# A change to a kernel

A Trainium2 kernel in Tile for eight cores. Each change is traced through the code before it is run; then its result is given, and at the end why.

## The inputs

From the reference program:

~~~python
D_MODEL = 1024
BATCH = 1
SEQ = 256
DEPTH = 1
NORM_EPS = 1e-5
ATT_HEAD_DIM = 128
ATT_HEADS_PER_GROUP = 4
DILATED_GROUPS = ((128, 1), (512, 4), (2048, 16))
N_ATT_GROUPS = len(DILATED_GROUPS)
N_ATT_HEADS = N_ATT_GROUPS * ATT_HEADS_PER_GROUP
ATT_OUT_WIDTH = ATT_HEADS_PER_GROUP * ATT_HEAD_DIM
REL_BUCKETS = 32
REL_MAX_DIST = 2048
RET_HEADS = 4
RET_DK = 128
RET_DV = 256
RET_CHUNK = 128
ROPE_BASE = 10000.0
PROJ_SPLITS = (
    N_ATT_HEADS * ATT_HEAD_DIM, N_ATT_HEADS * ATT_HEAD_DIM, N_ATT_HEADS * ATT_HEAD_DIM,
    RET_HEADS * RET_DK, RET_HEADS * RET_DK,
    RET_HEADS * RET_DV, RET_HEADS * RET_DV,
    D_MODEL, D_MODEL,
)
PROJ_WIDTH = sum(PROJ_SPLITS)
PROJ_OFFSETS = tuple(int(v) for v in np.cumsum(PROJ_SPLITS)[:-1])
N_EXPERTS = 32
TOP_K = 4
D_EXPERT = 1024
SWIGLU_LIMIT = 7.0
SWIGLU_ALPHA = 1.702
MOE_BLOCK = 256
kernel_name = "hybrid_dilated_retention_moe_block"
_drawn_inputs = setup_float32
def setup_float32(seed: int = 0) -> dict:
    key = jax.random.key(0)
    ks = jax.random.split(key, 16)
    D = D_MODEL
    nrm = jax.random.normal
    ret_w = RET_HEADS * RET_DV
    return {
        "x": nrm(ks[0], (BATCH, SEQ, D), jnp.float32),
        "norm_mix_g": 1.0 + 0.02 * nrm(ks[1], (DEPTH, D), jnp.float32),
        "w_in": nrm(ks[2], (DEPTH, D, PROJ_WIDTH), jnp.float32) * D ** -0.5,
        "rel_bias": 0.5 * nrm(ks[3], (REL_BUCKETS, N_ATT_HEADS), jnp.float32),
        "w_att_branch": nrm(ks[4], (DEPTH, ATT_OUT_WIDTH, D), jnp.float32) * ATT_OUT_WIDTH ** -0.5,
        "w_ret_branch": nrm(ks[5], (DEPTH, ret_w, D), jnp.float32) * ret_w ** -0.5,
        "w_out": nrm(ks[6], (DEPTH, D, D), jnp.float32) * D ** -0.5,
        "norm_ffn_g": 1.0 + 0.02 * nrm(ks[7], (DEPTH, D), jnp.float32),
        "w_router": nrm(ks[8], (DEPTH, D, N_EXPERTS), jnp.float32) * D ** -0.5,
        "b_router": 0.01 * nrm(ks[9], (DEPTH, N_EXPERTS), jnp.float32),
        "w1": nrm(ks[10], (DEPTH, N_EXPERTS, D, 2 * D_EXPERT), jnp.float32) * D ** -0.5,
        "b1": 0.01 * nrm(ks[11], (DEPTH, N_EXPERTS, 2 * D_EXPERT), jnp.float32),
        "w2": nrm(ks[12], (DEPTH, N_EXPERTS, D_EXPERT, D), jnp.float32) * D_EXPERT ** -0.5,
        "b2": 0.01 * nrm(ks[13], (DEPTH, N_EXPERTS, D), jnp.float32),
        "norm_final_g": 1.0 + 0.02 * nrm(ks[14], (D,), jnp.float32),
    }
def setup_float32(seed=0):
    import zlib
    import numpy as np
    out = dict(_drawn_inputs(seed))
    spreads = {}
    factors = {'b1': 8.0, 'b2': 8.0, 'norm_final_g': 2.874}
    for name, (base, spread) in spreads.items():
        noise = np.random.default_rng([zlib.crc32(name.encode()), seed]).standard_normal(out[name].shape)
        drawn = base * np.exp(spread * noise) if base else spread * noise
        out[name] = jnp.asarray(drawn.astype(out[name].dtype))
    for name, factor in factors.items():
        out[name] = (out[name] * factor).astype(out[name].dtype)
    return out
def setup_inputs():
    return {k: jnp.asarray(v).astype(jnp.bfloat16) for k, v in setup_float32(0).items()}
~~~

## The kernel

This version passes the check below. Parts that the changes do not touch are left out, as marked.

~~~python
import math
from contextlib import ExitStack
import ml_dtypes
import numpy as np
import concourse.bass as bass
import concourse.tile as tile
from concourse import mybir
from concourse.libnrt import PhysicalAddress
from concourse.replica_groups import get_dma_mask_from_physical, logical_to_physical_core_id
F32 = mybir.dt.float32
BF = mybir.dt.bfloat16
ALU = mybir.AluOpType
ACTF = mybir.ActivationFunctionType
AX = mybir.AxisListType
GROUPS = [list(range(8))]
CORES = ("core_a", "core_b", "hbm")
CAP = 64
NA, NB = 5, 4
DEPTH = 4
EPS = 1e-5
def input_shard_spec():
    return {
        "w1": (None, CORES, None, None),
        "b1": (None, CORES, None),
        "w2": (None, CORES, None, None),
        "b2": (None, CORES, None),
    }
def _t5_bucket(d):
    d_f = np.maximum(d, 1).astype(np.float32)
    large = 16 + (np.log(d_f / np.float32(16)) / np.float32(math.log(2048 / 16)) * np.float32(16)).astype(np.int32)
    large = np.minimum(large, 31)
    return np.where(d < 16, d, large)
def _constants():
    n = np.arange(384)
    dist = 255 - n
# ... lines 36 to 47 left out
def kernel(tc, ins, outs):
# ... lines 49 to 54 left out
    u_dram = nc.dram_tensor("u_scratch", [3, 384], BF)
# ... lines 56 to 58 left out
    V, S, G, T = nc.vector, nc.scalar, nc.gpsimd, nc.tensor
    NOSYNC = mybir.DependencyInfo(mybir.DependencyClass.NoSync, mybir.DependencyReason.DATA)
    SYNC = mybir.DependencyInfo(mybir.DependencyClass.Sync, mybir.DependencyReason.SCHED_ONLY)
    with ExitStack() as outer:
        keep = outer.enter_context(tc.tile_pool(name="keep", bufs=1))
        ring_a = outer.enter_context(tc.tile_pool(name="ring_a", bufs=NA))
        left = ExitStack()
        right = ExitStack()
        p0 = outer.enter_context(tc.tile_pool(name="p0", bufs=1))
        p1 = left.enter_context(tc.tile_pool(name="p1", bufs=1))
        pj = right.enter_context(tc.tile_pool(name="pj", bufs=1, side="right"))
        work = right.enter_context(tc.tile_pool(name="work", bufs=1, side="right"))
        xt = p1.tile([128, 2, 1024], BF, name="xt")
        xv = x_d[0].rearrange("(t p) d -> p t d", p=128)
        nc.sync.dma_start(out=xt[:], in_=xv)
        pid = nc.partition_id()
        odd = pid % 2
        j = pid // 2
        wdmas = []
        def chain(d):
            if len(wdmas) >= DEPTH:
                tc.add_manual_dep(d.ins, wdmas[-DEPTH].ins.name, SYNC, reason="stream depth")
            wdmas.append(d)
        def wdma(out_ap, in_ap, **kw):
            chain(nc.sync.dma_start(out=out_ap, in_=in_ap, **kw))
        grow = pj.tile([1, 1024], BF, name="grow")
        S.dma_start(out=grow[:], in_=ins["norm_mix_g"][0:1, :])
        onehot = pj.tile([35, 384], BF, name="onehot")
        S.dma_start(out=onehot[:], in_=c_onehot[:, :])
        rel3 = pj.tile([35, 3], BF, name="rel3")
        rv4 = ins["rel_bias"].rearrange("b (g h) -> b g h", g=3)
        G.dma_start(out=rel3[0:32, :].unsqueeze(2), in_=rv4[:, :, bass.ds(j, 1)])
        lgt = pj.tile([128, 1], F32, name="lgt")
        G.dma_start(out=lgt[:], in_=c_lg[:, bass.ds(j, 1)].partition_broadcast(128))
        vec = pj.tile([72, 128], BF, name="vec")
        G.dma_start(out=vec[64:72, :], in_=ins["norm_ffn_g"][0].rearrange("(k p) -> k p", p=128))
        G.dma_start(out=vec[0:64, :], in_=ins["b1"][0].rearrange("e (m p) -> (e m) p", p=128))
        wr = p1.tile([128, 32], BF, name="wr")
        G.dma_start(out=wr[:], in_=ins["w_router"][0][bass.ds(pid * 128, 128), :])
        wrk = pj.tile([128, 8, 32], BF, name="wrk")
        G.dma_start(out=wrk[:], in_=ins["w_router"][0].rearrange("(p k) n -> p k n", k=8))
        gk = pj.tile([128, 8], BF, name="gk")
        G.dma_start(out=gk[:], in_=ins["norm_ffn_g"][0].rearrange("(p k) -> p k", k=8))
        rope = pj.tile([128, 2, 2, 64], F32, name="rope")
        G.dma_start(out=rope[:], in_=c_rope[:, :, :].rearrange("(t p) s f -> p t s f", p=128), cond=(odd == 1))
        win = pj.tile([128, 8, 1152], BF, name="win")
        wv = w_in.rearrange("(k p) n -> p k n", p=128)
        par = j % 2
        pair_off = par * 1024 + (j // 2) * 256
        for b, ro in enumerate((0, 5632, 6656)):
            dst = win[:, :, b * 256 : (b + 1) * 256]
            if b == 0:
                nc.sync.dma_start(out=dst, in_=wv[:, :, bass.ds(pair_off, 256)], cond=(odd == 0))
            else:
                off = b * 1536 + pair_off + odd * (ro - b * 1536) + odd * j * 256 - odd * pair_off
                wdma(dst, wv[:, :, bass.ds(off, 256)])
        for b in range(3):
            nc.sync.dma_start(
                out=win[:, :, 768 + b * 128 : 768 + (b + 1) * 128],
                in_=wv[:, :, bass.ds(b * 1536 + 512 + j * 128, 128)],
                cond=(odd == 0),
            )
        for i in range(2):
            nc.sync.dma_start(
                out=win[:, :, i * 128 : (i + 1) * 128],
                in_=wv[:, :, bass.ds(4608 + 512 * i + j * 128, 128)],
                cond=(odd == 1),
            )
        wg = pj.tile([128, 8, 256], BF, name="wg")
        for i in range(2):
            wdma(
                wg[:, :, i * 128 : (i + 1) * 128], wv[:, :, bass.ds(7680 + 1024 * i + pid * 128, 128)]
            )
        wba = pj.tile([128, 1024], BF, name="wba")
        wbr = pj.tile([128, 2, 1024], BF, name="wbr")
        nc.sync.dma_start(out=wba[:], in_=ins["w_att_branch"][0][bass.ds(j * 128, 128), :], cond=(odd == 0))
        nc.sync.dma_start(
            out=wbr[:],
            in_=ins["w_ret_branch"][0][bass.ds(j * 256, 256), :].rearrange("(a p) n -> p a n", p=128),
            cond=(odd == 1),
        )
        wout = p1.tile([128, 8, 128], BF, name="wout")
        wor = pj.tile([128, 1024], BF, name="wor")
        wdma(wor[:], ins["w_out"][0][bass.ds(pid * 128, 128), :])
        wdma(wout[:], ins["w_out"][0].rearrange("(k p) n -> p k n", p=128)[:, :, bass.ds(pid * 128, 128)])
        xo = p1.tile([128, 2, 128], BF, name="xo")
        br = p1.tile([128, 32], BF, name="br")
        b2t = keep.tile([4, 1024], BF, name="b2t")
        gfin = keep.tile([128, 128], BF, name="gfin")
        wtiles = []
        rings = [ring_a]
        def load_w(n):
            e, r = divmod(n, 3)
            t = rings[-1].tile([128, 8192], BF, name="wt", tag="wt")
            if r < 2:
                v = t[:].rearrange("p (k h n) -> p k h n", k=8, h=2)
                src = w1[e].rearrange("(k p) (h n) -> p k h n", p=128, h=2)
                for kk in range(4):
                    k2 = slice(2 * kk, 2 * kk + 2)
                    for h in range(2):
                        wdma(v[:, k2, h, :], src[:, k2, h, r * 512 : (r + 1) * 512])
            else:
                v = t[:].rearrange("p (k n) -> p k n", k=8)
                src = w2[e].rearrange("(k p) n -> p k n", p=128)
                if e < 3:
                    for kk in range(8):
                        wdma(v[:, kk, :], src[:, kk, :])
                else:
                    for q in range(4):
                        f = slice(q * 256, (q + 1) * 256)
# ... lines 169 to 171 left out
        ident = keep.tile([128, 128], BF, name="ident")
        anti = pj.tile([128, 128], BF, name="anti")
        ltri = p1.tile([128, 128], BF, name="ltri")
        identf = keep.tile([128, 128], F32, name="identf")
        ones = keep.tile([128, 128], BF, name="ones")
# ... lines 177 to 179 left out
        mhalf = keep.tile([128, 2], F32, name="mhalf")
        V.memset(mhalf[:], -0.5)
        lnscale = pj.tile([128, 1], F32, name="lnscale")
        V.memset(lnscale[:], float(-0.5 * math.log(128.0)))
        warm = pj.tile([128, 1], F32, name="warm")
        S.activation(warm[:], lnscale[:], ACTF.Exp)
        vpid = nc.vector.partition_id()
        def rsqrt_eps(dst, mean):
            V.tensor_scalar(dst, mean, EPS, None, ALU.add)
            return G.tensor_tensor(dst, dst, mhalf[:], ALU.pow)
        outer_cc = ExitStack()
        gT = keep.tile([4, 2, 128], BF, name="gT")
        PgT = keep.tile([128, 2, 256], BF, name="PgT")
        xg = keep.tile([128, 8, 4 * CAP], BF, name="xg")
        vecT = keep.tile([128, 72], F32, name="vecT")
        pos = keep.tile([128, 2, 4], F32, name="pos")
        go = keep.tile([128, 2, 4], F32, name="go")
        gob = keep.tile([128, 2, 4], BF, name="gob")
        P = keep.tile([128, 2, 4, CAP], BF, name="P")
        count = keep.tile([128, 1], mybir.dt.int32, name="count")
        x2o = keep.tile([128, 2, 128], F32, name="x2o")
        iota64 = p1.tile([128, CAP], F32, name="iota64")
        with tc.psum_pool(name="ps", bufs=1) as ps:
            ssq = pj.tile([128, 2], F32, name="ssq")
            h = pj.tile([128, 2, 1024], BF, name="h")
            pay1 = p0.tile([128, 8, 256], F32, name="pay1")
            got1 = p0.tile([128, 8, 256], F32, name="got1")
            xgm = pay1[:].rearrange("p (t a) f -> p t (a f)", t=2)
            hl = pj.tile([128, 2, 1024], BF, name="hl")
            junk = hl[:, 0, :]
            gBs = []
            for hh in range(2):
                gb = ps.tile([128, 512], F32, name="gB", tag="a", bufs=3)
# ... lines 213 to 222 left out
            rs1 = pj.tile([128, 2], F32, name="rs1")
# ... lines 224 to 226 left out
            tpv = ps.tile([128, 72], BF, name="tpv", tag="tp", bufs=2)
            T.transpose(tpv[:], vec[:], ident[:72, :72])
            V.tensor_copy(vecT[:], tpv[:])
            hT = pj.tile([128, 8, 256], BF, name="hT")
            for k in range(8):
                tp = ps.tile([128, 2, 128], BF, name="tp", tag="tp", bufs=2)
# ... lines 233 to 235 left out
                if k % 2 == 0:
                    S.copy(hT[:, k, :], tpf)
                else:
                    V.tensor_copy(hT[:, k, :], tpf)
            G.affine_select(anti[:], ones[:], [[1, 128]], ALU.is_equal, 0.0, base=-127, channel_multiplier=1)
            V.tensor_copy(rel3[32:35, :], ident[32:35, 32:35])
            vpar = (vpid // 2) % 2
            relp = pj.tile([35, 3], BF, name="relp")
            V.tensor_copy(relp[:, 0:1], rel3[:, bass.ds(vpar * 2, 1)])
            V.tensor_copy(relp[:, 1:2], rel3[:, 1:2])
            V.tensor_copy(relp[:, 2:3], rel3[:, bass.ds(2 - vpar * 2, 1)])
            ups = ps.tile([3, 384], F32, name="ups", tag="a", bufs=3)
            T.matmul(ups[:], relp[:], onehot[:], start=True, stop=True)
            ub = pj.tile([3, 384], BF, name="ub")
            V.tensor_copy(ub[:], ups[:])
            G.dma_start(out=u_dram[:, :], in_=ub[:])
            tz = pj.tile([128, 3, 256], BF, name="tz")
            G.dma_start(out=tz[:], in_=bass.AP(u_dram, 0, [[1, 128], [384, 3], [1, 256]]), cond=(odd == 0))
            ij = got1[:, 0:2, :]
            G.iota(ij, [[-128, 2], [1, 256]], base=0, channel_multiplier=-1, allow_small_or_imprecise_dtypes=True)
            dec = pj.tile([128, 2, 256], F32, name="dec")
            S.activation(dec[:], ij, ACTF.Exp, bias=lnscale[:], scale=lgt[:])
            G.affine_select(dec[:], dec[:], [[-128, 2], [1, 256]], ALU.is_ge, 0.0, base=0, channel_multiplier=-1)
            G.affine_select(ltri[:], ones[:], [[1, 128]], ALU.is_gt, 0.0, base=0, channel_multiplier=-1)
            G.iota(iota64[:], [[1, CAP]], base=0, channel_multiplier=0, allow_small_or_imprecise_dtypes=True)
            V.tensor_copy(xo[:], xt[:, :, bass.ds(vpid * 128, 128)])
            G.dma_start(out=br[:], in_=ins["b_router"][0:1, :].partition_broadcast(128))
            G.dma_start(out=b2t[:], in_=ins["b2"][0])
            G.dma_start(
                out=gfin[:],
                in_=ins["norm_final_g"]
                .rearrange("(a d) -> a d", a=1)[:, bass.ds(pid * 128, 128)]
                .partition_broadcast(128),
            )
            for n in range(NA):
                load_w(n)
            weff = p1.tile([128, 32], F32, name="weff")
            xoT = p1.tile([128, 256], F32, name="xoT")
            wrf = p1.tile([128, 32], F32, name="wrf")
            sgate = pj.tile([128, 2, 256], F32, name="sgate")
            def side_work(q):
                gwr = q.tile([128, 8, 32], F32, name="gwr")
                V.tensor_tensor(gwr[:], wrk[:], gk[:].unsqueeze(2).to_broadcast([128, 8, 32]), ALU.mult)
                ghl = q.tile([128, 8, 2, 32], BF, name="ghl")
                V.tensor_copy(ghl[:, :, 0, :], gwr[:])
                V.tensor_tensor(ghl[:, :, 1, :], gwr[:], ghl[:, :, 0, :], ALU.subtract)
                worT = q.tile([128, 8, 128], BF, name="worT")
                for k2 in range(4):
                    tp = ps.tile([128, 2, 128], BF, name="tpw", tag="tp", bufs=2)
                    for i in range(2):
                        T.transpose(tp[:, i, :], wor[:].rearrange("p (n k) -> p k n", k=8)[:, 2 * k2 + i, :], ident[:])
                    S.copy(worT[:, 2 * k2 : 2 * k2 + 2, :], tp[:])
                pwe = ps.tile([128, 64], F32, name="pwe", tag="a", bufs=3)
                for k in range(8):
                    T.matmul(
                        pwe[:], worT[:, k, :], ghl[:, k, :, :].rearrange("p a n -> p (a n)"), start=k == 0, stop=k == 7
                    )
                V.tensor_copy(weff[:], pwe[:, 0:32])
                V.tensor_tensor(weff[:], weff[:], pwe[:, 32:64], ALU.add)
                tp = ps.tile([128, 2, 128], BF, name="tpx", tag="tp", bufs=2)
                for t in range(2):
                    T.transpose(tp[:, t, :], xo[:, t, :], ident[:])
                V.tensor_copy(xoT[:], tp[:].rearrange("p t q -> p (t q)"))
                gfo = q.tile([128, 1], F32, name="gfo")
                V.tensor_copy(gfo[:], vecT[:, bass.ds(vpid + 64, 1)])
                V.tensor_scalar(wrf[:], wr[:], gfo[:], None, ALU.mult)
                for i in range(2):
                    pp = ps.tile([128, 256], F32, name="pg", tag="a", bufs=3)
                    for k in range(8):
                        T.matmul(pp[:], wg[:, k, i * 128 : (i + 1) * 128], hT[:, k, :], start=k == 0, stop=k == 7)
                    S.activation(sgate[:, i, :], pp[:], ACTF.Tanh, scale=0.5)
                V.tensor_scalar(sgate[:], sgate[:], 0.5, 0.5, ALU.mult, ALU.add)
            got2 = p0.tile([128, 8, 256], BF, name="got2")
            pay3 = p0.tile([128, 194], F32, name="pay3")
            got3 = p0.tile([128, 8, 194], F32, name="got3")
            qgot = p0.tile([128, 768], BF, name="qgot")
            qown = pj.tile([128, 1536], BF, name="qown")
            cc = outer_cc.enter_context(
                tc.collective(replica_groups=GROUPS, shared_outs=[got1[:], got2[:], got3[:], qgot[:]], sems=4)
            )
            with tc.If(odd == 0) as role0:
                for a in range(2):
                    for half in range(2):
                        slot = (1 - vpar) if half else vpar
                        pp = ps.tile([128, 256], F32, name="pp", tag="a", bufs=3)
                        for k in range(8):
                            c0 = a * 256 + half * 128
                            T.matmul(pp[:], win[:, k, c0 : c0 + 128], hT[:, k, :], start=k == 0, stop=k == 7)
                        V.tensor_scalar(
                            qown[:, bass.ds(slot * 768 + a * 256, 256)], pp[:], 1.0 if a else 128**-0.5, None, ALU.mult
                        )
                for t in range(2):
                    pp = ps.tile([128, 256], F32, name="pp", tag="a", bufs=3)
                    for k in range(8):
                        T.matmul(
                            pp[:], hT[:, k, t * 128 : (t + 1) * 128], win[:, k, 512:768], start=k == 0, stop=k == 7
                        )
                    for half in range(2):
                        slot = (1 - vpar) if half else vpar
                        V.tensor_copy(
                            qown[:, bass.ds(slot * 768 + 512 + t * 128, 128)], pp[:, half * 128 : (half + 1) * 128]
                        )
            with role0.Else():
                V.memset(qown[:, 768:1536], 0.0)
            for arm in tc.SwitchCoreId([mybir.EngineType.Pool]):
                r = arm.logical % 8
                phys = logical_to_physical_core_id(arm.logical - r + (r ^ 2))
                target = PhysicalAddress.from_phys(phys)
                cc.remote_dma(
                    qgot[:],
                    qown[:, 768:1536],
                    remote_sem=cc.sems[3],
                    pid=target.pnc,
                    routing_id=target.rid,
                    dma_engine_mask=get_dma_mask_from_physical(arm.pa.phys, phys),
                )
            cc.wait_inc(cc.sems[3], 16, acquire=[qgot[:]])
            def retention(q):
                hlT = win[:, :, 768:1024]
                for t in range(2):
                    V.scalar_tensor_tensor(
                        hl[:, t, :], xgm[:, t, :], rs1[:, t : t + 1], h[:, t, :], ALU.mult, ALU.subtract
                    )
                rqk = ps.tile([128, 2, 256], F32, name="rqk", tag="b")
                for t in range(2):
                    for k in range(8):
                        T.matmul(
                            rqk[:, t, :],
                            hT[:, k, t * 128 : (t + 1) * 128],
                            win[:, k, 0:256],
                            start=t == 0 and k == 0,
# ... lines 367 to 369 left out
                for k in range(8):
                    tp = ps.tile([128, 2, 128], BF, name="tpl", tag="tp", bufs=2)
                    for t in range(2):
                        T.transpose(tp[:, t, :], hl[:, t, k * 128 : (k + 1) * 128], ident[:])
                    if k % 2 == 0:
                        S.copy(hlT[:, k, :], tp[:].rearrange("p t q -> p (t q)"))
                    else:
                        V.tensor_copy(hlT[:, k, :], tp[:].rearrange("p t q -> p (t q)"))
                for t in range(2):
# ... lines 379 to 388 left out
                qkr = q.tile([128, 2, 2, 64, 2], F32, name="qkr")
                cosb, sinb = rope[:, :, 0, :], rope[:, :, 1, :]
                for s in range(2):
                    t1, t2 = r5[:, :, s, :, 0], r5[:, :, s, :, 1]
                    for o, (c1, c2, op) in enumerate(((cosb, sinb, ALU.subtract), (sinb, cosb, ALU.add))):
                        ta = q.tile([128, 2, 64], F32, name="ta", bufs=2)
                        tb = q.tile([128, 2, 64], F32, name="tb", bufs=2)
# ... lines 396 to 398 left out
                vr = q.tile([128, 2, 256], F32, name="vr")
                gr = q.tile([128, 2, 256], F32, name="gr")
                sg = q.tile([128, 2, 256], F32, name="sg")
                qkT = q.tile([128, 2, 256], F32, name="qkT")
                for t in range(2):
                    pp = ps.tile([128, 512], F32, name="pvg", tag="a", bufs=3)
                    for i, src in enumerate((hT, hlT)):
                        for k in range(8):
                            T.matmul(
                                pp[:],
                                src[:, k, t * 128 : (t + 1) * 128],
                                win[:, k, 256:768],
                                start=i == 0 and k == 0,
                                stop=i == 1 and k == 7,
                            )
                    V.tensor_copy(vr[:, t, :], pp[:, 0:256])
                    S.activation(gr[:, t, :], pp[:, 256:512], ACTF.Copy, scale=0.5)
                    S.activation(sg[:, t, :], pp[:, 256:512], ACTF.Tanh, scale=0.5)
                    if t == 0:
                        for s in range(2):
                            tp = ps.tile([128, 2, 128], F32, name="tpr", tag="tp", bufs=2)
# ... lines 420 to 423 left out
                            V.tensor_copy(qkT[:, s, :], tp[:].rearrange("p t q -> p (t q)"))
                V.scalar_tensor_tensor(sg[:], sg[:], 1.0, gr[:], ALU.add, ALU.mult)
                sT = q.tile([128, 2, 256], F32, name="sT")
                for t in range(2):
                    pp = ps.tile([128, 256], F32, name="prs", tag="a", bufs=3)
# ... lines 429 to 436 left out
                pret = ps.tile([128, 2, 256], F32, name="pret", tag="b")
# ... lines 438 to 440 left out
                side_work(q)
                mv = q.tile([128, 2, 2], F32, name="mv")
                for t in range(2):
                    st = q.tile([128, 6], F32, name="st", bufs=2)
                    V.bn_stats(st[:], pret[:, t, :])
                    V.bn_aggr(mv[:, t, :], st[:])
                rv = q.tile([128, 2], F32, name="rv")
                rsqrt_eps(rv[:], mv[:, :, 1])
                rns = []
                for t in range(2):
                    rn = q.tile([128, 256], F32, name="rn", bufs=2)
# ... lines 452 to 455 left out
                retT = q.tile([128, 2, 2, 256], BF, name="retT")
                for t in range(2):
                    rn = rns[t]
                    if t == 0:
                        V.tensor_scalar(rn[:], rn[:], rv[:, 0:1], None, ALU.mult)
                    else:
                        S.activation(rn[:], rn[:], ACTF.Copy, scale=rv[:, 1:2])
                    tp = ps.tile([128, 2, 128], F32, name="tpo", tag="tp", bufs=2)
                    for s in range(2):
# ... lines 465 to 467 left out
                    V.tensor_tensor(retT[:, 1, :, t * 128 : (t + 1) * 128], tp[:], hi, ALU.subtract)
                return [(wbr[:, s, :], retT[:, u, s, :]) for u in range(2) for s in range(2)]
            def attention(q):
                qk = q.tile([128, 2, 256], BF, name="qk")
                for a in range(2):
                    pp = ps.tile([128, 256], F32, name="pp", tag="a", bufs=3)
                    for k in range(8):
                        c0 = 768 + a * 128
                        T.matmul(pp[:], win[:, k, c0 : c0 + 128], hT[:, k, :], start=k == 0, stop=k == 7)
                    S.activation(qk[:, a, :], pp[:], ACTF.Copy, scale=1.0 if a else 128**-0.5)
                vm = q.tile([128, 256], BF, name="vm")
                qs = [qown[:, 0:256], qk[:, 0, :], qgot[:, 0:256]]
                ks = [qown[:, 256:512], qk[:, 1, :], qgot[:, 256:512]]
                va = [qown[:, 512:768], vm[:], qgot[:, 512:768]]
                def values(t):
                    pp = ps.tile([128, 128], F32, name="pv", tag="a", bufs=3)
                    for k in range(8):
                        T.matmul(
                            pp[:], hT[:, k, t * 128 : (t + 1) * 128], win[:, k, 1024:1152], start=k == 0, stop=k == 7
                        )
                    S.copy(vm[:, t * 128 : (t + 1) * 128], pp[:])
                comb = q.tile([128, 256], BF, name="comb")
                for t in (1, 0):
                    nk = 128 * (t + 1)
                    sc = ps.tile([128, 3, 256], F32, name="sc", tag="sc")
# ... lines 493 to 511 left out
                    mx = q.tile([128, 1], F32, name="mx", bufs=2)
                    V.tensor_reduce(mx[:], sc[:, :, :nk], AX.XY, ALU.max, negate=True)
                    pe = q.tile([128, 3, 256], F32, name="pe", bufs=2)
                    den = q.tile([128, 1], F32, name="den", bufs=2)
                    S.activation(pe[:, :, :nk], sc[:, :, :nk], ACTF.Exp, bias=mx[:], accum_out=den[:])
                    V.reciprocal(den[:], den[:])
                    pn = q.tile([128, 3, 256], BF, name="pn", bufs=2)
                    V.tensor_scalar(pn[:, :, :nk], pe[:, :, :nk], den[:], None, ALU.mult)
                    pTs = []
                    for s in range(t + 1):
                        tp = ps.tile([128, 3, 128], BF, name="tpp", tag="tp", bufs=2)
                        for g in range(3):
                            T.transpose(tp[:, g, :], pn[:, g, s * 128 : (s + 1) * 128], ident[:])
                        pT = q.tile([128, 3, 128], BF, name="pT", bufs=3)
                        if s == 0:
                            V.tensor_copy(pT[:], tp[:])
                        else:
                            S.copy(pT[:], tp[:])
                        pTs.append(pT)
                    if t == 1:
                        values(0)
                    po = ps.tile([128, 128], F32, name="po", tag="b")
# ... lines 534 to 542 left out
                    V.tensor_copy(comb[:, t * 128 : (t + 1) * 128], po[:])
                return [(wba[:], comb[:])]
            def branch(operands):
                for m in range(8):
                    pp = ps.tile([128, 256], F32, name="pbr", tag="a", bufs=3)
                    for i, (w, v) in enumerate(operands):
                        T.matmul(
                            pp[:], w[:, m * 128 : (m + 1) * 128], v, start=i == 0, stop=i == len(operands) - 1
                        )
                    if m % 2 == 0:
                        V.tensor_copy(pay1[:, m, :], pp[:])
                    else:
                        S.copy(pay1[:, m, :], pp[:])
            with tc.If(odd == 0) as role:
                with tc.tile_pool(name="patt", bufs=1, side="right") as q:
                    branch(attention(q))
                    side_work(q)
            with role.Else():
                with tc.tile_pool(name="pret", bufs=1, side="right") as q:
                    branch(retention(q))
            def exchange(i, dst, src, **pattern):
                inc = cc.remote_dma_broadcast_einops(dst[:], src, remote_sem=cc.sems[i], **pattern)
                cc.wait_inc(cc.sems[i], inc, acquire=[dst[:]])
            exchange(
                0, got1, pay1[:].rearrange("p s f -> p (s f)"),
                rearrange="R p (S f) -> S p R f", sizes={"S": 8},
            )
            pg = right.enter_context(tc.tile_pool(name="pg", bufs=1, side="right", reuse_waits="tile"))
            got1v = got1[:].rearrange("p (r a) f -> p a f r", a=2)
            prs = pg.tile([128, 256], F32, name="prs")
            V.tensor_reduce(prs[:], got1v[:, 1, :, :], AX.X, ALU.add)
            m1 = pg.tile([128, 256], F32, name="m1")
            m1b = pg.tile([128, 256], F32, name="m1b")
            G.tensor_tensor(m1[:], got1[:, 0, :], got1[:, 2, :], ALU.add)
            G.tensor_tensor(m1b[:], got1[:, 4, :], got1[:, 6, :], ALU.add)
            mT = p1.tile([128, 256], F32, name="mT")
            V.tensor_tensor(mT[:], prs[:], sgate[:, 1, :], ALU.mult)
            V.tensor_tensor(m1[:], m1[:], m1b[:], ALU.add)
            V.tensor_tensor(m1[:], m1[:], sgate[:, 0, :], ALU.mult)
            pay2 = p0.tile([128, 256], BF, name="pay2")
            V.tensor_tensor(pay2[:], mT[:], m1[:], ALU.add)
            exchange(1, got2, pay2[:], repeat="R p f -> S p R f")
            V.tensor_tensor(mT[:], mT[:], m1[:], ALU.add)
            right.close()
            p3 = left.enter_context(tc.tile_pool(name="p3", bufs=1))
            work = left.enter_context(tc.tile_pool(name="work3", bufs=1))
            hf = got2[:].rearrange("p (t a) f -> p t (a f)", t=2)
            mo = p3.tile([128, 2, 4], F32, name="mo")
            rings.append(outer.enter_context(tc.tile_pool(name="ring_b", bufs=NB, side="right", reuse_waits="tile")))
            for n in range(NA, NA + NB):
                load_w(n)
            p3f = pay3[:, 128:194]
            got3b = got3[:, :, 0:128].bitcast(BF)
            pl = ps.tile([128, 2, 32], F32, name="pl", tag="a", bufs=3)
            for t in range(2):
                T.matmul(pl[:, t, :], mT[:, t * 128 : (t + 1) * 128], weff[:], start=True, stop=False)
                T.matmul(pl[:, t, :], xoT[:, t * 128 : (t + 1) * 128], wrf[:], start=False, stop=True)
            V.tensor_copy(p3f[:, 0:64], pl[:].rearrange("p t n -> p (t n)"))
            pd = ps.tile([128, 2, 128], F32, name="pd", tag="a", bufs=3)
            for t in range(2):
                for k in range(8):
                    T.matmul(
                        pd[:, t, :], got2[:, k, t * 128 : (t + 1) * 128], wout[:, k, :], start=k == 0, stop=k == 7
                    )
            V.tensor_tensor(x2o[:], pd[:], xo[:], ALU.add)
            for t in range(2):
                junk2 = work.tile([128, 128], F32, name="junk2", bufs=2)
                S.activation(junk2[:], x2o[:, t, :], ACTF.Square, scale=1 / 32, accum_out=p3f[:, 64 + t : 65 + t])
            V.tensor_copy(pay3[:, 0:128].bitcast(BF), x2o[:].rearrange("p t n -> p (t n)"))
            exchange(2, got3, pay3[:], repeat="R p f -> S p R f")
            outer_cc.close()
            logit = work.tile([128, 2, 32], F32, name="logit")
            mask = p3.tile([128, 2, 32], F32, name="mask")
            gate = p3.tile([128, 2, 32], F32, name="gate")
            negs = work.tile([128, 2], F32, name="negs")
# ... lines 618 to 621 left out
            sums = work.tile([128, 2], F32, name="sums")
            V.tensor_reduce(sums[:], got3[:, :, 192:194].rearrange("p r n -> p n r"), AX.X, ALU.add)
            rs2 = p3.tile([128, 2], F32, name="rs2")
# ... lines 625 to 632 left out
            lsum = work.tile([128, 64], F32, name="lsum")
# ... lines 634 to 639 left out
            for t in range(2):
                m8 = work.tile([128, 8], F32, name="m8", bufs=2)
# ... lines 642 to 644 left out
            for t in range(2):
                rp = work.tile([128, 32], F32, name="rp", bufs=2)
# ... lines 647 to 650 left out
            mob = p3.tile([128, 2, 4], BF, name="mob")
# ... lines 652 to 655 left out
            ppos = ps.tile([128, 2, 4], F32, name="ppos", tag="b")
# ... lines 657 to 659 left out
            maskb = work.tile([128, 2, 32], BF, name="maskb")
            V.tensor_copy(maskb[:], mask[:])
            ptot = ps.tile([128, 32], F32, name="ptot", tag="tp", bufs=2)
# ... lines 663 to 665 left out
            V.tensor_scalar(pos[:], pos[:], -1.0, None, ALU.add)
            def build_p():
                for t in range(2):
                    V.tensor_tensor(
                        P[:, t, :, :],
                        iota64[:].unsqueeze(1).to_broadcast([128, 4, CAP]),
                        pos[:, t, :].unsqueeze(2).to_broadcast([128, 4, CAP]),
                        ALU.is_equal,
                    )
            def gather_k(ps, k):
                pp = ps.tile([128, 256], F32, name="pxg", tag="a", bufs=3)
# ... lines 677 to 689 left out
            def gates(t):
                ex = work.tile([128, 32], F32, name="ex", bufs=2)
                S.activation(ex[:], logit[:, t, :], ACTF.Exp, bias=negs[:, t : t + 1])
                gs = work.tile([128, 1], F32, name="gs", bufs=2)
                V.scalar_tensor_tensor(
                    gate[:, t, :], ex[:], 1.0, mask[:, t, :], ALU.mult, ALU.mult, accum_out=gs[:]
                )
                V.reciprocal(gs[:], gs[:])
                V.tensor_scalar(gate[:, t, :], gate[:, t, :], gs[:], None, ALU.mult)
# ... lines 699 to 707 left out
        tail = outer.enter_context(tc.tile_pool(name="tail", bufs=1, reuse_waits="tile"))
        work = outer.enter_context(tc.tile_pool(name="work2", bufs=2, reuse_waits="tile"))
        partf = pay1[:].rearrange("p s f -> p (s f)")[:, 0:1024]
        goh = tail.tile([128, 2, 4], F32, name="goh")
# ... lines 712 to 716 left out
        with tc.psum_pool(name="ps2", bufs=1, reuse_waits="tile") as ps:
            banks = [[ps.tile([128, 2, 256], F32, name=f"acc{t}{h}") for h in range(2)] for t in range(2)]
            acc = [[banks[t][q % 2][:, q // 2, :] for q in range(4)] for t in range(2)]
            def build_pgt():
                Pg = tail.tile([128, 2, 4, CAP], BF, name="Pg")
# ... lines 722 to 729 left out
                for p in range(2):
                    tp = ps.tile([128, 2, 128], BF, name="tpg", tag="gu", bufs=2)
# ... lines 732 to 736 left out
                tpg = ps.tile([4, 2, 128], BF, name="tpgT", tag="gu", bufs=2)
                for t in range(2):
                    T.transpose(tpg[:, t, :], gob[:, t, :], ident[:])
                V.tensor_copy(gT[:], tpg[:])
            def add_b2():
                for t in range(2):
                    for q in range(4):
                        T.matmul(
                            acc[t][q],
                            gT[:, t, :],
                            b2t[:, q * 256 : (q + 1) * 256],
                            start=False,
                            stop=False,
                            skip_group_check=True,
                        )
            state = {"n": NA + NB, "ring": 0}
            def load_next():
                if state["n"] < 12:
                    rings.append(rings[0] if state["ring"] < NA else rings[1])
                    state["ring"] = (state["ring"] + 1) % (NA + NB)
                    load_w(state["n"])
                    state["n"] += 1
            def overflow(q):
# ... lines 760 to 763 left out
                for k in range(8):
                    tp = ps.tile([128, 2, 128], BF, name="tpf", tag="gu", bufs=2)
# ... lines 766 to 773 left out
                gov = q.tile([128, 2, 4], F32, name="gov")
# ... lines 775 to 778 left out
                for e in range(4):
                    gvb = g2[:, 1536:2048].bitcast(F32).rearrange("p (t n) -> p t n", t=2)
                    V.tensor_copy(gvb, gov[:, :, e : e + 1].to_broadcast([128, 2, 128]))
                    pgb = ps.tile([128, 256], F32, name="pgb", tag="py")
# ... lines 783 to 786 left out
                    for m in range(8):
# ... lines 788 to 791 left out
                        gu = ps.tile([128, 2, 256], F32, name="guf", tag="gu", bufs=2)
# ... lines 793 to 795 left out
                        gc = work.tile([128, 4, CAP], F32, name="gc")[:].rearrange("p a s -> p (a s)")
                        V.tensor_scalar(gc, gu[:, 0, :], b1v[:, e, 0, m : m + 1], 7.0, ALU.add, ALU.min)
                        uc = work.tile([128, 4, CAP], F32, name="uc")[:].rearrange("p a s -> p (a s)")
                        V.tensor_scalar(uc, gu[:, 1, :], b1v[:, e, 1, m : m + 1], 7.0, ALU.add, ALU.min)
                        V.tensor_scalar(uc, uc, -7.0, 1.0, ALU.max, ALU.add)
                        th = work.tile([128, 4, CAP], F32, name="th")[:].rearrange("p a s -> p (a s)")
# ... lines 802 to 804 left out
                        af = q.tile([128, 256], BF, name="af")
# ... lines 806 to 827 left out
                )
                cc2.wait_inc(cc2.sems[2], inc, acquire=[redo])
                pf = ps.tile([128, 256], F32, name="pf", tag="gu", bufs=2)
                for r in range(8):
# ... lines 832 to 834 left out
                inc = cc2.remote_dma_broadcast_einops(got5, pay5, remote_sem=cc2.sems[3], repeat="R p f -> S p R f")
                cc2.wait_inc(cc2.sems[3], inc, acquire=[got5])
                V.tensor_copy(got4, got5)
            def w1_half(ps, wt, e, r, act):
                gu = ps.tile([128, 2, 4, CAP], F32, name="gu", bufs=2)
# ... lines 840 to 849 left out
                gub = work.tile([128, 2, 4, CAP], F32, name="gub")
# ... lines 851 to 858 left out
                gc = work.tile([128, 4, CAP], F32, name="gc")
                V.tensor_scalar(gc[:], gub[:, 0], 7.0, None, ALU.min)
                th = work.tile([128, 4, CAP], F32, name="th")
                S.activation(th[:], gc[:], ACTF.Tanh, scale=0.851)
                uc = work.tile([128, 4, CAP], F32, name="uc")
                V.tensor_scalar(uc[:], gub[:, 1], 7.0, -7.0, ALU.min, ALU.max)
                V.scalar_tensor_tensor(uc[:], uc[:], 1.0, gc[:], ALU.add, ALU.mult)
                V.scalar_tensor_tensor(act[:, r * 4 : r * 4 + 4, :], th[:], 1.0, uc[:], ALU.add, ALU.mult)
            def w2_part(e, act, py, chunks):
                for m in chunks:
                    for k in range(8):
                        T.matmul(
                            py[:, m, :],
                            wtiles[3 * e + 2][:, k, m * 128 : (m + 1) * 128],
                            act[:, k, :],
                            start=k == 0,
                            stop=k == 7,
                        )
            def to_rows(yT, ytp, yb, chunks):
                for m in chunks:
                    T.transpose(ytp[:, m, :], yT[:, m, :, :].rearrange("p a s -> p (a s)"), ident[:])
                half = slice(chunks[0], chunks[-1] + 1)
                (S.copy if chunks[0] % 4 == 0 else V.tensor_copy)(yb[:, half, :], ytp[:, half, :])
            def combine(p, yb, q):
                for t in range(2):
                    T.matmul(
                        acc[t][q],
                        PgT[:, p, t * 128 : (t + 1) * 128],
                        yb.rearrange("p m d -> p (m d)"),
                        start=p == 0 and q < 2,
                        stop=p == 1,
                        skip_group_check=True,
                    )
            for e in range(4):
                act = work.tile([128, 8, CAP], BF, name="act")
# ... lines 894 to 899 left out
                if e < 3:
                    py = ps.tile([128, 8, CAP], F32, name="py")
                if e % 2 == 0:
                    yT = work.tile([128, 8, 2, CAP], BF, name="yT")
# ... lines 904 to 908 left out
                if e == 1:
                    yb = work.tile([128, 8, 128], BF, name="yb", bufs=1)
                    ytp = ps.tile([128, 8, 128], BF, name="ytp")
# ... lines 912 to 916 left out
                if e == 1:
                    rx = ring_a.tile([128, 8192], BF, name="wt", tag="wt")
# ... lines 919 to 924 left out
                if e == 3:
                    def finish(q, yq):
                        ytp = ps.tile([128, 2, 128], BF, name="ytpq", tag="py" if q % 2 else "ytp")
                        yb = work.tile([128, 2, 128], BF, name="ybq")
                        for m in range(2):
                            lhs = yT[:, 2 * q + m, 0, :], yq[:, m, :]
                            for a in range(2):
                                T.transpose(ytp[64 * a : 64 * a + 64, m, :], lhs[a], ident[:])
                        (S.copy if q % 2 == 0 else V.tensor_copy)(yb[:], ytp[:])
                        combine(1, yb[:], q)
                        f = slice(q * 256, (q + 1) * 256)
                        V.tensor_copy(part[:, 0, f], acc[0][q])
                        S.copy(part[:, 1, f], acc[1][q])
                    yqs = []
                    for q in range(4):
                        py = ps.tile([128, 2, CAP], F32, name="pyq", tag="gu", bufs=2)
# ... lines 941 to 949 left out
                        yq = work.tile([128, 2, CAP], BF, name="yq")
# ... lines 951 to 961 left out
            )
            cc2.wait_inc(cc2.sems[0], inc, acquire=[redf])
            yfin = work.tile([128, 2, 128], F32, name="yfin", bufs=1)
            for t in range(2):
                pf = ps.tile([128, 128], F32, name="pf", tag="ytp" if t == 0 else "py")
# ... lines 967 to 969 left out
            def finish_rows(dst):
                junk3 = work.tile([128, 2, 128], F32, name="junk3", bufs=1)
                rows = dst[:, 0:128].bitcast(BF).rearrange("p (t d) -> p t d", t=2)
                for t in range(2):
                    S.activation(
                        junk3[:, t, :], yfin[:, t, :], ACTF.Square, scale=1 / 32, accum_out=dst[:, 128 + t : 129 + t]
                    )
                    V.tensor_tensor(rows[:, t, :], yfin[:, t, :], gfin[:], ALU.mult)
            finish_rows(pay4)
            inc = cc2.remote_dma_broadcast_einops(got4, pay4, remote_sem=cc2.sems[1], repeat="R p f -> S p R f")
            cc2.wait_inc(cc2.sems[1], inc, acquire=[got4])
            tc.no_sync_barrier()
            with tc.If(most > CAP):
                with tc.tile_pool(name="over", bufs=1) as q:
                    overflow(q)
            sq = work.tile([128, 2], F32, name="sq")
            V.tensor_reduce(sq[:], got4[:, :, 128:130].rearrange("p r n -> p n r"), AX.X, ALU.add)
            rf = work.tile([128, 2], F32, name="rf")
# ... lines 988 to 997 left out
~~~

## The check

Each version is built for the chip and then run in the instruction-level simulator with its race detector on. The run must end, and the outputs must be finite and agree with the reference within bounds. A version can fail by a data race, a semaphore race, a deadlock, NaN or inf, wrong values, a read of memory that it has not written, or a refusal by the build. The simulator fills memory that was never written with NaN and refuses most reads of bytes that still belong to an earlier tile. Tile gives a tile its slot at its first write; tiles of one tag take their slots in the order in which the code first writes them, while other ready work may be reordered; a deadlock over slots is found when the kernel is built. The race detector takes semaphore waits and drains, with what follows from them, as order. Queue order serves between TensorE's matmuls and transposes, except in the row-tile case below; on another engine it does not order a compute instruction's write after an earlier compute instruction's read, whatever the distance. It also counts as data races, when nothing orders them, two engines on one PSUM bank and 32-partition quadrant, reads included; two matmuls from different row tiles of one tiling mode into one bank and quadrant; and two Pool instructions in which different Q7 cores both read or both write the same 16 partitions, the cores being counted from each operand's start partition. A wait on an engine's compute instruction covers its earlier compute instructions. Most reads of SBUF or PSUM bytes last written under another tensor's name are refused, padding included.

## Change 1, to the kernel above

~~~diff
--- before.py
+++ after.py
@@ -125,10 +125,7 @@
                 cond=(odd == 1),
             )
         wg = pj.tile([128, 8, 256], BF, name="wg")
-        for i in range(2):
-            wdma(
-                wg[:, :, i * 128 : (i + 1) * 128], wv[:, :, bass.ds(7680 + 1024 * i + pid * 128, 128)]
-            )
+        wdma(wg[:], wv[:, :, bass.ds(7680 + odd * 1024 + j * 256, 256)])
         wba = pj.tile([128, 1024], BF, name="wba")
         wbr = pj.tile([128, 2, 1024], BF, name="wbr")
         nc.sync.dma_start(out=wba[:], in_=ins["w_att_branch"][0][bass.ds(j * 128, 128), :], cond=(odd == 0))
@@ -273,7 +270,8 @@
             xoT = p1.tile([128, 256], F32, name="xoT")
             wrf = p1.tile([128, 32], F32, name="wrf")
             sgate = pj.tile([128, 2, 256], F32, name="sgate")
-            def side_work(q):
+            gsend = hl[:, 0, :].bitcast(F32)[:, 0:256]
+            def side_work(q, i):
                 gwr = q.tile([128, 8, 32], F32, name="gwr")
                 V.tensor_tensor(gwr[:], wrk[:], gk[:].unsqueeze(2).to_broadcast([128, 8, 32]), ALU.mult)
                 ghl = q.tile([128, 8, 2, 32], BF, name="ghl")
@@ -299,19 +297,22 @@
                 gfo = q.tile([128, 1], F32, name="gfo")
                 V.tensor_copy(gfo[:], vecT[:, bass.ds(vpid + 64, 1)])
                 V.tensor_scalar(wrf[:], wr[:], gfo[:], None, ALU.mult)
-                for i in range(2):
+                for half in range(2):
                     pp = ps.tile([128, 256], F32, name="pg", tag="a", bufs=3)
                     for k in range(8):
-                        T.matmul(pp[:], wg[:, k, i * 128 : (i + 1) * 128], hT[:, k, :], start=k == 0, stop=k == 7)
-                    S.activation(sgate[:, i, :], pp[:], ACTF.Tanh, scale=0.5)
-                V.tensor_scalar(sgate[:], sgate[:], 0.5, 0.5, ALU.mult, ALU.add)
+                        T.matmul(
+                            pp[:], wg[:, k, half * 128 : (half + 1) * 128], hT[:, k, :], start=k == 0, stop=k == 7
+                        )
+                    dst = sgate[:, i, :] if half == i else gsend
+                    S.activation(dst, pp[:], ACTF.Tanh, scale=0.5)
+                    V.tensor_scalar(dst, dst, 0.5, 0.5, ALU.mult, ALU.add)
             got2 = p0.tile([128, 8, 256], BF, name="got2")
             pay3 = p0.tile([128, 194], F32, name="pay3")
             got3 = p0.tile([128, 8, 194], F32, name="got3")
             qgot = p0.tile([128, 768], BF, name="qgot")
             qown = pj.tile([128, 1536], BF, name="qown")
             cc = outer_cc.enter_context(
-                tc.collective(replica_groups=GROUPS, shared_outs=[got1[:], got2[:], got3[:], qgot[:]], sems=4)
+                tc.collective(replica_groups=GROUPS, shared_outs=[got1[:], got2[:], got3[:], qgot[:], sgate[:]], sems=5)
             )
             with tc.If(odd == 0) as role0:
                 for a in range(2):
@@ -336,19 +337,25 @@
                             qown[:, bass.ds(slot * 768 + 512 + t * 128, 128)], pp[:, half * 128 : (half + 1) * 128]
                         )
             with role0.Else():
-                V.memset(qown[:, 768:1536], 0.0)
-            for arm in tc.SwitchCoreId([mybir.EngineType.Pool]):
-                r = arm.logical % 8
-                phys = logical_to_physical_core_id(arm.logical - r + (r ^ 2))
-                target = PhysicalAddress.from_phys(phys)
-                cc.remote_dma(
-                    qgot[:],
-                    qown[:, 768:1536],
-                    remote_sem=cc.sems[3],
-                    pid=target.pnc,
-                    routing_id=target.rid,
-                    dma_engine_mask=get_dma_mask_from_physical(arm.pa.phys, phys),
-                )
+                V.memset(qown[:, 768:776], 0.0)
+            def to_core(flip, sem, pick):
+                for arm in tc.SwitchCoreId([mybir.EngineType.Pool]):
+                    r = arm.logical % 8
+                    phys = logical_to_physical_core_id(arm.logical - r + (r ^ flip))
+                    target = PhysicalAddress.from_phys(phys)
+                    dst, src = pick(r)
+                    cc.remote_dma(
+                        dst,
+                        src,
+                        remote_sem=sem,
+                        pid=target.pnc,
+                        routing_id=target.rid,
+                        dma_engine_mask=get_dma_mask_from_physical(arm.pa.phys, phys),
+                    )
+            def pair_half(r):
+                n = 8 if r % 2 else 768
+                return qgot[:, 0:n], qown[:, 768 : 768 + n]
+            to_core(2, cc.sems[3], pair_half)
             cc.wait_inc(cc.sems[3], 16, acquire=[qgot[:]])
             def retention(q):
                 hlT = win[:, :, 768:1024]
@@ -438,7 +445,7 @@
                 T.matmul(pret[:, 0, :], sT[:, 0, 0:128], vr[:, 0, :], start=True, stop=True)
                 T.matmul(pret[:, 1, :], sT[:, 0, 128:256], vr[:, 0, :], start=True, stop=False)
                 T.matmul(pret[:, 1, :], sT[:, 1, 128:256], vr[:, 1, :], start=False, stop=True)
-                side_work(q)
+                side_work(q, 1)
                 mv = q.tile([128, 2, 2], F32, name="mv")
                 for t in range(2):
                     st = q.tile([128, 6], F32, name="st", bufs=2)
@@ -556,17 +563,21 @@
             with tc.If(odd == 0) as role:
                 with tc.tile_pool(name="patt", bufs=1, side="right") as q:
                     branch(attention(q))
-                    side_work(q)
+                    side_work(q, 0)
             with role.Else():
                 with tc.tile_pool(name="pret", bufs=1, side="right") as q:
                     branch(retention(q))
-            def exchange(i, dst, src, **pattern):
+            def exchange(i, dst, src, after=None, **pattern):
                 inc = cc.remote_dma_broadcast_einops(dst[:], src, remote_sem=cc.sems[i], **pattern)
+                if after is not None:
+                    after()
                 cc.wait_inc(cc.sems[i], inc, acquire=[dst[:]])
             exchange(
                 0, got1, pay1[:].rearrange("p s f -> p (s f)"),
+                after=lambda: to_core(1, cc.sems[4], lambda r: (sgate[:, r % 2, :], gsend)),
                 rearrange="R p (S f) -> S p R f", sizes={"S": 8},
             )
+            cc.wait_inc(cc.sems[4], 16, acquire=[sgate[:]])
             pg = right.enter_context(tc.tile_pool(name="pg", bufs=1, side="right", reuse_waits="tile"))
             got1v = got1[:].rearrange("p (r a) f -> p a f r", a=2)
             prs = pg.tile([128, 256], F32, name="prs")
~~~

### Trace

1. The diff, hunk by hunk.
 - `wg`: two `wdma` of 128 columns become one of 256 at `7680 + odd * 1024 + j * 256`. The shape [128, 8, 256] stays.
 - `gsend`: a new F32 view [128, 256] of `hl[:, 0, :]`. `side_work` gains a parameter `i`.
 - Gate loop in `side_work`: the loop name becomes `half`, and the destination is `sgate[:, i, :]` or `gsend`. PSUM tag "a", bufs=3, as before.
 - `tc.collective`: `sgate[:]` joins `shared_outs`, and `sems` goes from 4 to 5.
 - The odd arm's memset of `qown` shrinks to columns 768:776. The Pool arms become `to_core(flip, sem, pick)`, and odd cores send 8 columns.
 - `side_work(q, 1)` in `retention`, `side_work(q, 0)` in the even arm.
 - `exchange` gains `after`. Exchange 0 calls `to_core(1, cc.sems[4], ...)` between send and wait, then comes `cc.wait_inc(cc.sems[4], 16, acquire=[sgate[:]])`.

2. Does `wg` hold the intended columns? Pair j is cores 2j and 2j+1. Core 4 has j=2, odd=0 and offset 7680+512=8192; the old gate-0 columns were 7680+512 for core 4 and 7680+640 for core 5. So half 0 belongs to the even core and half 1 to the odd core, both of gate 0. Core 5 starts at 7680+1024+512=9216, which is gate 1 for cores 4 and 5. Core 7 (j=3) starts at 9472 and ends at 9728, the end of gate 1 (7680+2048). The two old copies become one in the `wdmas` chain, so later chain links move by one; each link still points from a newer copy to an older one, so no cycle follows.

3. Is `gsend` a legal view? `hl` is BF [128, 2, 1024], so `hl[:, 0, :]` is 2048 bytes per partition, or 512 F32 elements, and the first 256 take 1024 bytes. ScalarE and VectorE write it in SBUF as 4-byte elements at an aligned start. On odd cores, `hl` is written by `scalar_tensor_tensor` and read by the `tpl` transposes before `side_work`; the Tile dependency on the same tile orders the new write after those reads. On even cores only `junk` used `hl[:, 0, :]`. No space is added.

4. Does the shorter pair transfer leave a hole? On an odd core, `pair_half` gives n=8, the source is `qown[:, 768:776]`, and `V.memset(qown[:, 768:776], 0.0)` writes precisely that. On an even core n=768, all columns 768:1536. With flip 2, parity is preserved, so an even core receives 768 columns from an even core. The printed readers of `qgot` are `qs`, `ks`, `va` in `attention`, which is the even arm. The increment remains 16 per transfer and the wait is 16. This closes.

5. Semaphore 4: `sems=5` gives index 4. With flip 1, core 0 sends to 1 and 1 to 0, one transfer of 16 each, and one wait for 16. The send is placed before the exchange 0 wait in code, so each core of the pair can send without its partner's gate. No cycle is visible.

6. Is the intended routing sound? Sender r writes `sgate[:, r % 2, :]` on its partner. An even sender should deliver gate 0 into the odd core's row 0; an odd sender should deliver gate 1 into the even core's row 1. The plan needs the even core to fill its own row 0 and the odd core its own row 1. That depends on the value of `i` when `dst` is chosen.

7. What is `i` at that line? The signature is `def side_work(q, i):`. Unchanged lines between the diff's hunks read:
 `for k2 in range(4):` ... `for i in range(2):` ... `T.transpose(tp[:, i, :], wor[:].rearrange("p (n k) -> p k n", k=8)[:, 2 * k2 + i, :], ident[:])`.
 This loop is in the same function, so it rebinds the parameter. First trip k2=0: i goes 0, 1. Middle trip k2=2: 0, 1. Last trip k2=3: 0, 1. Python leaves i=1 afterwards. The later loops in the function use `k`, `t` and `half`, so nothing restores it. In the old code the gate loop bound `i` afresh, so the leftover did not matter.

8. Odd arm, `side_work(q, 1)`: i=1 is right by coincidence. half 0 goes to `gsend` (gate 1 for the even core) and half 1 to `sgate[:, 1, :]`. The odd core's send lands in the even core's row 1.

9. Even arm, `side_work(q, 0)`: i has become 1. At half=0, `half == i` is false and `dst = gsend`: the even core's own gate 0 goes into the send buffer. At half=1, `dst = sgate[:, 1, :]`: the odd core's gate 0 goes into row 1. Row 0 gets no local write.

10. Does something else write row 0 on an even core? The partner has odd r, so `sgate[:, r % 2, :]` is `sgate[:, 1, :]`. The printed code writes `sgate` only in `side_work` and through this transfer. `acquire=[sgate[:]]` orders reads after the wait but carries no data. `sgate` is a bufs=1 tile of `pj` under its own name, with no earlier tile in its slot. Row 0 on cores 0, 2, 4, 6 is therefore never written.

11. Who reads it? After exchange 0, `V.tensor_tensor(m1[:], m1[:], sgate[:, 0, :], ALU.mult)` runs on every core. On even cores it reads 256 F32 elements per partition that were never written, which the simulator fills with NaN. In the code the result goes on to `pay2` and is broadcast to all cores. On odd cores, row 0 instead holds the even core's gate: finite but wrong.

12. A second fault follows from step 9: the even core's local ACT and VectorE writes to row 1 meet the partner's remote write to the same bytes. The partner sends after its own `branch(retention(q))`; the printed lines show no wait by it on the even core's `side_work`. Whether the collective's ready signal covers the gap is not printed, and the Trainium skill does not say. This race is possible, while step 11's read needs no particular schedule.

13. The remaining place: `right.close()` frees `hl` and `sgate` while the collective is open. `sgate` is acquired before its readers, and `gsend` is a tracked source as `qown` is; how the collective's exit treats a closed shared tile is not shown. No verdict rests on it.

14. Weighing: the certain fault is the rebound `i`, giving a read of unwritten `sgate[:, 0, :]` on even cores. The forecast is an unwritten read, with its NaN as the alternative label and the row 1 overwrite as a possible race reported earlier.

Verdict before the run: it reads memory that it has not written, or goes out of bounds (chance of passing: 3 in 100).

### Result

The version failed with a data race.

~~~text
concourse.bass_interp.WorkerRaceCondition: Worker process crashed during simulation: 1 (exit code 1), 5 (exit code 1)
Worker 1 raised bass_rust.RaceCondition: Multi-core race on sgate_320: prior op issued by core 0, current op issued by core 1 (detected on core 0)
WRITE(sgate_320) without proper synchronization with prior op WRITE(sgate_320) which is core 0 DVE instruction #54, but this WRITE is only synchronized with core 0 DVE instructions through #9.
Prior Instruction I-1120 : DVE TensorScalarPtr wait:S[Activation_88]>=29 out=[dt.float32@sgate_320_set+256:[[512, 128], [1, 256]]] in=[dt.float32@sgate_320_set+256:[[512, 128], [1, 256]], 0.5, 0.5] op0=AluOpType.mult reverse0=False op1=AluOpType.add reverse1=False apply_transpose=False is_tensor_scalar_addr=False is_scalar_tensor_tensor=False is_tensor_tensor_scan=False negate_second_output=False  update:S[DVE_88]++1 layer=timed_kernel
Current Instruction I-1422 :  PL RemoteDMAHostgenTriggerAnt wait:S[monotonic_255]>=R[Pool_monotonic_255_cnt] out=[dt.float32@sgate_320_set+256:[[512, 128], [1, 256]]] in=[dt.float32@hl_197_set:[[1024, 128], [1, 256]]] local_sem_update=SyncUpdate(sync_type='semaphore', id=132, ant_name='DMAHOSTGEN3_88', update_mode='sem-add-imm', update_value=16, update_reg=None) dma_engine_masks=[65535] alu_ops=[0] n_srcs=[1] n_dsts=[1] dst_core_ids=[4] dst_routing_ids=[0] dst_write_sems=[105] dst_write_sem_names=['collective_4_88'] src_core_ids=[256] src_read_sems=[256] src_read_sem_names=['']  layer=timed_ke [cut]
Prior Instruction Traceback:
File "kernel.py", line 566, in kernel
side_work(q, 0)
File "kernel.py", line 308, in side_work
V.tensor_scalar(dst, dst, 0.5, 0.5, ALU.mult, ALU.add)
Current Instruction Traceback:
File "kernel.py", line 575, in kernel
exchange(
E
~~~

## Trying a fix

Steps 7, 9 and 12 found it. I-1120, core 0's DVE instruction #54 from `side_work(q, 0)`, writes `sgate` at element 256, row 1; core 1's I-1422 writes the same row. The cut traceback ends in `exchange(`. The `wor` transpose loop must stop rebinding parameter `i`.

~~~diff
--- before.py
+++ after.py
@@ -281,6 +281,6 @@
                 for k2 in range(4):
                     tp = ps.tile([128, 2, 128], BF, name="tpw", tag="tp", bufs=2)
-                    for i in range(2):
-                        T.transpose(tp[:, i, :], wor[:].rearrange("p (n k) -> p k n", k=8)[:, 2 * k2 + i, :], ident[:])
+                    for s in range(2):
+                        T.transpose(tp[:, s, :], wor[:].rearrange("p (n k) -> p k n", k=8)[:, 2 * k2 + s, :], ident[:])
                     S.copy(worT[:, 2 * k2 : 2 * k2 + 2, :], tp[:])
                 pwe = ps.tile([128, 64], F32, name="pwe", tag="a", bufs=3)
~~~

With `i` still 0 on even cores, half 0 fills local row 0 and half 1 fills `gsend`; the partner's row 1 then touches no bytes written locally. Odd cores keep row 1 and receive row 0. Both rows are filled before the readers, which wait for semaphore 4. No count or space changes. The remaining risk is a hidden fault in reusing `hl` or closing `pj` inside the collective; both looked ordered, so passing is likely. Chance of passing: 84 in 100.

The patched version passed the check.

The run confirms the rebound name as the fault: one renamed loop index removed the report, and nothing else failed behind it. The patched version was not run on a chip. The patch cures the fault, since even cores now fill row 0 and `gsend` with the intended halves. It adds no wait and gives up no part of the change. The other loops of `side_work` that follow use `k`, `t` and `half`, so no second place needs mending.

## Why change 1 failed

By the check, off TensorE only semaphore waits and drains, with what follows from them, order accesses here; two such writes to the same bytes without them race, across cores too. Before the change the gate loop bound its own index, and no core wrote `sgate` remotely.

A chip would be harmed too, by the code: row 0 of an even core is never written, yet `m1` is multiplied by it. Not run on a chip.

The trace in hindsight. Steps 7 to 9 found the cause, and step 12 found the reported pair, including the exact bytes. The error is the ranking in steps 12 and 14. Step 14 made the read of `sgate[:, 0, :]` its verdict and left the race as a possible earlier report. No step checked when that read can run: `cc.wait_inc(cc.sems[4], 16, acquire=[sgate[:]])` covers both rows, so the read waits for the partner's push, and the detector judges that push when it is made.

Step 12 called the race only possible, but the detector needs only the absence of an order. No printed line orders core 0's `side_work` before core 1's send, since each core sends after its own branch. Step 5 is right that a core can send without its partner's gate, but the place of the send before the exchange 0 wait is not the reason. `cc.wait_inc` declares a count and holds this core's later accesses of its `acquire=` buffers, here `got1`, and `gsend` is not among them, so it would not have held a send of `gsend` placed after it either.

The unwritten row named in steps 10 and 11 is a real second fault of the same slip, masked here. The patched version does not have it: with `i` still 0, even cores write `sgate[:, 0, :]`.

To carry over. When a parameter is added to a function, check that no loop inside it reuses the name before the parameter is read. When one slip gives both an unwritten read and a colliding remote write, check whether the read's `acquire=` puts it behind that write.
